# A change to a kernel

A Trainium2 kernel in Tile. Each change is traced through the code before it is run; then its result is given, and at the end why.

## The inputs

From the reference program:

~~~python
D_MODEL = 2048
BATCH = 1
SEQ = 256
DEPTH = 1
CONV_WIDTH = 4
CHUNK = 64
N_BRANCH = 3
BRANCH_WIDTH = D_MODEL // 2
LRU_WIDTH = BRANCH_WIDTH
LRU_BLOCKS = 16
LRU_BLOCK_DIM = LRU_WIDTH // LRU_BLOCKS
LRU_C = 8.0
GLA_HEADS = 4
GLA_DK = D_MODEL // 16
GLA_DV = BRANCH_WIDTH // GLA_HEADS
GLA_LOWRANK = 16
GLA_TAU = 16.0
DN_HEADS = 8
DN_DK = D_MODEL // 16
DN_DV = BRANCH_WIDTH // DN_HEADS
D_FF = 4 * D_MODEL
DEEPNORM_ALPHA = (2.0 * DEPTH) ** 0.25
DEEPNORM_BETA = (8.0 * DEPTH) ** -0.25
LN_EPS = 1e-5
NORM_EPS = 1e-6
IN_SPLITS = (
    LRU_WIDTH,
    LRU_WIDTH,
    GLA_HEADS * GLA_DK,
    GLA_HEADS * GLA_DK,
    GLA_HEADS * GLA_DV,
    GLA_LOWRANK,
    GLA_HEADS * GLA_DV,
    DN_HEADS * (2 * DN_DK + DN_DV),
    DN_HEADS,
    DN_HEADS,
    DN_HEADS * DN_DV,
    N_BRANCH * D_MODEL,
)
D_IN = sum(IN_SPLITS)
kernel_name = 'hybrid_rglru_gla_gdn_deepnorm'
_first_inputs = setup_inputs
_narrow_inputs = setup_inputs
~~~

The reference program's inputs, by name, type and shape:

~~~text
x: float32 [1, 256, 2048]
w_in: float32 [1, 2048, 15392]
lru_conv_w: float32 [1, 4, 1024]
lru_conv_b: float32 [1, 1024]
lru_wa: float32 [1, 16, 64, 64]
lru_ba: float32 [1, 1024]
lru_wi: float32 [1, 16, 64, 64]
lru_bi: float32 [1, 1024]
lru_lambda: float32 [1, 1024]
gla_wa2: float32 [1, 16, 512]
gla_ba2: float32 [1, 512]
gla_norm_g: float32 [1, 256]
dn_conv_w: float32 [1, 4, 3072]
dn_a_log: float32 [1, 8]
dn_dt_bias: float32 [1, 8]
dn_norm_g: float32 [1, 128]
w_branch: float32 [1, 3, 1024, 2048]
b_gate: float32 [1, 3, 2048]
w_out: float32 [1, 2048, 2048]
ln1_g: float32 [1, 2048]
ln1_b: float32 [1, 2048]
mlp_w1: float32 [1, 2048, 8192]
mlp_b1: float32 [1, 8192]
mlp_w2: float32 [1, 8192, 2048]
mlp_b2: float32 [1, 2048]
ln2_g: float32 [1, 2048]
ln2_b: float32 [1, 2048]
~~~

## The kernel

This version passes the check below. Parts that the changes do not touch are left out, as marked.

~~~python
from contextlib import ExitStack
import concourse.bass as bass
import concourse.tile as tile
from concourse import mybir
from concourse._compat import with_exitstack
F32 = mybir.dt.float32
F32R = mybir.dt.float32r
U32 = mybir.dt.uint32
AF = mybir.ActivationFunctionType
ALU = mybir.AluOpType
P = 128
D = 2048
T = 256
KT = D // P
NT = T // P
FF = 4 * D
W = D // 2
ALPHA = 2.0 ** 0.25
LN_EPS = 1e-5
NORM_EPS = 1e-6
GELU_C = 0.7978845608028654
C_LRU_W = 0
C_LRU_B = C_LRU_W + 32
C_LRU_BA = C_LRU_B + 8
C_LRU_BI = C_LRU_BA + 8
C_DN_W = C_LRU_BI + 8
C_BA2 = C_DN_W + 96
C_GLA_G = C_BA2 + 4
C_DN_G = C_GLA_G + 2
C_BG = C_DN_G + 1
# ... lines 31 to 33 left out
C_DTB = C_BB1 + 16
C_SGN = C_DTB + 1
NPAR = C_SGN + 1
K_ID = 0
K_U = 128
K_SL = 256
K_GM = 384
K_M1 = 512
K_M2 = 640
K_ONE = 768
K_SCAN = 896
NCON = K_SCAN + 256
L_LAM = 0
L_ALOG = 8
NLAT = 9
R_ALR = 0
R_B = 32
R_A = 64
@with_exitstack
def trunk_kernel(ctx, tc, xw, xtok, par, lat, con, wab, wa2, wB, wV, wBr, wO, w1, w2a, w2b, rows, out):
    nc = tc.nc
    ve, sc, te, gp = nc.vector, nc.scalar, nc.tensor, nc.gpsimd
    const = ctx.enter_context(tc.tile_pool(name="const", bufs=1))
    big = ctx.enter_context(tc.tile_pool(name="big", bufs=1))
    wp = ctx.enter_context(tc.tile_pool(name="wp", bufs=3))
    b4 = ctx.enter_context(tc.tile_pool(name="b4", bufs=23))
    sm = ctx.enter_context(tc.tile_pool(name="sm", bufs=3))
    ps = ctx.enter_context(tc.tile_pool(name="ps", bufs=4, space=bass.MemoryType.PSUM))
    dr = ctx.enter_context(tc.tile_pool(name="dr", bufs=2, space=bass.MemoryType.DRAM))
    def mm_tile(name):
        return ps.tile([P, 512], F32, tag="mm", name=name)
    def mx_tile(name):
        return ps.tile([P, 512], F32, tag="mx", name=name)
    def b4_tile(name, shape, dt=F32):
        return b4.tile(shape, dt, tag="b4", name=name)
    def t2_tile(name, shape, dt=F32):
        return sm.tile(shape, dt, tag="t2", name=name, bufs=8)
    def t1_tile(name, shape, dt=F32):
        return sm.tile(shape, dt, tag="t1", name=name, bufs=6)
    def split(raw, hi, lo):
        i1 = sc.copy(hi, raw)
        i2 = ve.tensor_tensor(lo, raw, hi.bitcast(F32), ALU.subtract)
        return i1, i2
    xh = [big.tile([P, 8, T], F32R, tag="xh", name=f"xh{i}", bufs=2) for i in range(2)]
    xl = [big.tile([P, 8, T], F32R, tag="xl", name=f"xl{i}", bufs=2) for i in range(2)]
    class Job:
        def __init__(self, src, nk, mm, evac):
            self.src, self.nk, self.mm, self.evac = src, nk, mm, evac
    def load(job):
        job.raw = wp.tile([P, job.nk, P], F32, tag="raw", name="raw")
        nc.sync.dma_start(job.raw, job.src)
    def prep(job, keep=False):
        job.hi, job.lo = [], []
        for a in range(0, job.nk, 8):
            if keep:
                hi, lo = b4_tile("hik", [P, 8, P], F32R), b4_tile("lok", [P, 8, P], F32R)
            else:
                hi = wp.tile([P, 8, P], F32R, tag="hi", name="hi")
                lo = wp.tile([P, 8, P], F32R, tag="lo", name="lo")
            split(job.raw[:, a:a + 8, :], hi, lo)
            job.hi.append(hi)
            job.lo.append(lo)
    def mmB(acc, job, rh, rl, part, start, stop):
        hi, lo = job.hi[part], job.lo[part]
        for k in range(8):
            te.matmul(acc, lhsT=hi[:, k, :], rhs=rh[:, k, :], start=start and k == 0, stop=False)
            te.matmul(acc, lhsT=hi[:, k, :], rhs=rl[:, k, :], start=False, stop=False)
        for k in range(8):
            te.matmul(acc, lhsT=lo[:, k, :], rhs=rh[:, k, :], start=False, stop=stop and k == 7)
    def jobB(src, evac, rh=None, rl=None):
        rh, rl = rh or xh, rl or xl
        job = Job(src, 8 * len(rh), None, None)
        def mm():
            acc = mm_tile("accB")
            n = len(rh)
            for i in range(n):
                mmB(acc[:, :T], job, rh[i], rl[i], i, i == 0, i == n - 1)
            evac(acc[:, :T])
        job.mm = mm
        return job
    live = []
    def pump(dve, act):
        for gen in list(live):
            while dve > 0 and act > 0:
                try:
                    c = next(gen)
                except StopIteration:
                    live.remove(gen)
                    break
                if c is None:
                    break
                dve -= c[0]
                act -= c[1]
    def finish():
        while live:
            pump(1e9, 1e9)
    G0 = 4
    acc0 = [mx_tile("acc0") for _ in range(G0)]
    raws = []
    for k in range(KT):
        raw = b4_tile("raw0", [P, T + G0 * P])
        nc.sync.dma_start(raw, xw[:, k, :])
        raws.append(raw)
    pt = const.tile([P, NPAR], F32, name="pt")
    nc.sync.dma_start(pt, par)
    for k in range(KT):
        raw = raws[k]
        h, l = t2_tile("hi0", [P, G0, P], F32R), t2_tile("lo0", [P, G0, P], F32R)
        wv = raw[:, T:].rearrange("p (g c) -> p g c", c=P)
        kh, kl = xh[k // 8][:, k % 8, :], xl[k // 8][:, k % 8, :]
        sc.copy(h, wv)
        sc.copy(kh, raw[:, :T])
        ve.tensor_tensor(kl, raw[:, :T], kh.bitcast(F32), ALU.subtract)
        ve.tensor_tensor(l, wv, h.bitcast(F32), ALU.subtract)
        for i in range(G0):
            o = acc0[i][:, :T]
            te.matmul(o, lhsT=h[:, i, :], rhs=kh, start=k == 0, stop=False)
            te.matmul(o, lhsT=h[:, i, :], rhs=kl, start=False, stop=False)
            te.matmul(o, lhsT=l[:, i, :], rhs=kh, start=False, stop=k == KT - 1)
    ct = const.tile([P, NCON], F32, name="ct")
    lt = const.tile([P, NLAT], F32, name="lt")
    wa2_sb = const.tile([16, 512], F32, name="wa2_sb")
    wab_sb = [b4_tile(f"wab{i}", [P, 8, P]) for i in range(2)]
    def load_consts():
        nc.sync.dma_start(ct, con)
        nc.sync.dma_start(lt, lat)
        nc.sync.dma_start(wa2_sb, wa2)
        ve.tensor_copy(SLr, SL)
        ve.tensor_copy(ONEr, ONE)
    def load_wab():
        for i in range(2):
            nc.sync.dma_start(wab_sb[i], wab[:, 8 * i:8 * i + 8, :])
    ident = ct[:, K_ID:K_ID + P]
    U = ct[:, K_U:K_U + P]
    SL = ct[:, K_SL:K_SL + P]
    GM = ct[:, K_GM:K_GM + P].bitcast(U32)
    M1 = ct[:, K_M1:K_M1 + P]
    M2 = ct[:, K_M2:K_M2 + P]
    ONE = ct[:, K_ONE:K_ONE + P]
    SCAN = ct[:, K_SCAN:K_SCAN + 256]
    def col(c):
        return pt[:, c:c + 1]
    SLr = const.tile([P, P], F32R, name="SLr")
    ONEr = const.tile([P, P], F32R, name="ONEr")
    eps = const.tile([P, 4], F32, name="eps")
    gp.memset(eps[:, 0:1], 4 * NORM_EPS)
    gp.memset(eps[:, 1:2], NORM_EPS)
    gp.memset(eps[:, 2:3], 512 * NORM_EPS)
    gp.memset(eps[:, 3:4], LN_EPS)
    bgh = const.tile([P, 48], F32, name="bgh")
    ve.tensor_scalar(bgh, pt[:, C_BG:C_BG + 48], 0.5, None, ALU.mult)
    g4 = const.tile([P, 3], F32, name="g4")
    ve.tensor_scalar(g4, pt[:, C_GLA_G:C_GLA_G + 3], 0.25, None, ALU.mult)
    zs = const.tile([P, T], F32, name="zs")
    gtok = const.tile([P, NT, 8], F32, name="gtok")
    btok = const.tile([P, NT, 8], F32, name="btok")
    egr0 = const.tile([P, 8], F32, name="egr0")
    egc1 = const.tile([P, 8], F32, name="egc1")
    negc1 = const.tile([P, 8], F32, name="negc1")
    sp8 = const.tile([P, 8], F32, name="sp8")
    gk = []
    def evac_small(acc):
        ve.tensor_scalar(zs, acc, col(C_DTB), col(C_SGN), ALU.add, ALU.mult)
        live.append(gen_small())
    def gen_small():
        zg = b4_tile("zg", [P, 4, T])
# ... lines 200 to 216 left out
        lw = sm.tile([P, 5, 8], F32, tag="lw", name="lw", bufs=1)
        ve.tensor_copy(lz, zs)
        ve.tensor_copy(lw[:, 0, :], lt[:, L_LAM:L_LAM + 8])
        sets = [(zg, ge, gu, gr), (lz, le, lu, lr), (lw[:, 0, :], lw[:, 1, :], lw[:, 2, :], lw[:, 3, :])]
        for z, e, u, r in sets:
            ve.scalar_tensor_tensor(e, z, -1.0, z, ALU.mult, ALU.max)
        for z, e, u, r in sets:
            sc.activation(e, e, AF.Exp, scale=-1.0)
        acol = sm.tile([P, 1], F32, tag="acol", name="acol", bufs=1)
        sc.activation(acol, lt[:, L_ALOG:L_ALOG + 1], AF.Exp)
        ve.tensor_copy(lw[:, 4, :], lw[:, 1, :])
        for z, e, u, r in sets:
            ve.tensor_scalar(u, e, 1.0, None, ALU.add)
            ve.scalar_tensor_tensor(e, u, 1.0, e, ALU.subtract, ALU.subtract)
        for z, e, u, r in sets:
            sc.activation(u, u, AF.Ln)
        for z, e, u, r in sets:
            sc.activation(r, u, AF.Exp, scale=-1.0)
        yield (3, 3)
        for z, e, u, r in sets[::-1]:
            ve.tensor_tensor(e, e, r, ALU.mult)
            ve.tensor_tensor(u, u, e, ALU.subtract)
            if z is not zg and z is not lz:
                ve.tensor_tensor(u, u, lw[:, 4, :], ALU.min)
            ve.scalar_tensor_tensor(z, z, 0.0, u, ALU.min, ALU.subtract)
        yield (4.5, 0)
        ve.tensor_scalar(sp8, lw[:, 0, :], 8.0, None, ALU.mult)
        gk.append(zg)
        wt = lr
        sc.activation(wt, lz, AF.Exp)
        ve.tensor_scalar(wt[R_A:R_A + 32, :], lz[R_A:R_A + 32, :], acol[R_A:R_A + 32, :], None, ALU.mult)
        yield None
        p = mx_tile("p_bg")
        for tt in range(NT):
            te.transpose(p[:, tt * P:(tt + 1) * P], wt[:, tt * P:(tt + 1) * P], ident)
        pv = p[:, :T].rearrange("p (t c) -> p t c", c=P)
        ve.tensor_copy(btok, pv[:, :, R_B:R_B + 8])
        ve.tensor_copy(gtok, pv[:, :, R_A:R_A + 8])
        yield None
        p2 = mx_tile("p_gc")
        te.matmul(p2[:, 0:8], lhsT=SL, rhs=gtok[:, 0, :], start=True, stop=True)
        te.matmul(p2[:, 8:16], lhsT=U, rhs=gtok[:, 1, :], start=True, stop=True)
        sc.activation(egr0, p2[:, 0:8], AF.Exp)
        sc.activation(egc1, p2[:, 8:16], AF.Exp)
        ve.tensor_scalar(negc1, egc1, -1.0, None, ALU.mult)
        yield (1.5, 1.5)
        for h in range(4):
            ve.tensor_tensor_scan(ge[:, h, :], SCAN, zg[:, h, :], 0.0, ALU.mult, ALU.add)
        yield (1.6, 0)
        sc.activation(gu, ge, AF.Exp, scale=1.0 / 16)
        sc.activation(gr, ge, AF.Exp, scale=-1.0 / 16)
        gev = ge.rearrange("p h (c t) -> p (h c) t", t=64)
        zgv = zg.rearrange("p h (c t) -> p (h c) t", t=64)
        ve.tensor_tensor(zgv, gev[:, :, 63:64].to_broadcast([P, 16, 64]), gev, ALU.subtract)
        sc.activation(zg, zg, AF.Exp, scale=1.0 / 16)
        gla["eb"], gla["enb"], gla["ekd"] = gu, gr, zg
        yield (1.2, 3)
    def to_branch(src, hi, lo):
        sc.copy(hi, src)
        ve.tensor_tensor(lo, src, hi.bitcast(F32), ALU.subtract)
    yh = {}
    yl = {}
    def y_alloc(b):
        yh[b] = [b4_tile(f"yh{b}_{i}", [P, 4, T], F32R) for i in range(2)]
        yl[b] = [b4_tile(f"yl{b}_{i}", [P, 4, T], F32R) for i in range(2)]
    lru = {}
    def conv(acc, dst, c0, bias=None):
        if bias is None:
            sc.activation(dst, acc, AF.Copy, scale=col(c0 + 3))
        else:
            sc.activation(dst, acc, AF.Identity, scale=col(c0 + 3), bias=bias)
        for s in range(1, 4):
            ve.scalar_tensor_tensor(dst[:, s:], acc[:, :T - s], col(c0 + 3 - s), dst[:, s:], ALU.mult, ALU.add)
    def evac_lru_x(k):
        def f(acc):
            if k % 4 == 0:
                lru["xc", k // 4] = b4_tile("xc", [P, 4, T])
            conv(acc, lru["xc", k // 4][:, k % 4, :], C_LRU_W + 4 * k, col(C_LRU_B + k))
        return f
    def evac_lru_y(k):
        def f(acc):
            if k % 4 == 0:
                lru["y", k // 4] = b4_tile("yb", [P, 4, T])
            sc.copy(lru["y", k // 4][:, k % 4, :], acc)
            if k % 4 == 3:
                live.append(gen_lru(k // 4))
        return f
    def gen_lru(hf):
        xc, yb = lru["xc", hf], lru["y", hf]
        R = b4_tile("lruR", [P, 4, T])
        I = b4_tile("lruI", [P, 4, T])
        A = b4_tile("lruA", [P, 4, T])
        H = b4_tile("lruH", [P, 4, T])
        yield None
        for j in range(4):
# ... lines 312 to 317 left out
            yield (0, 1)
        sc.activation(H, yb, AF.Square)
        ve.tensor_scalar(H, H, 0.044715, 1.0, ALU.mult, ALU.add)
        yield (.6, 1)
        ve.tensor_tensor(H, H, yb, ALU.mult)
        yield (1.1, 0)
        sc.activation(H, H, AF.Tanh, scale=GELU_C)
# ... lines 325 to 328 left out
        for j in range(4):
            k = 4 * hf + j
            sc.activation(A[:, j, :], R[:, j, :], AF.Exp, scale=sp8[:, k:k + 1])
            sc.activation(R[:, j, :], R[:, j, :], AF.Tanh, scale=sp8[:, k:k + 1])
        sc.activation(I, A, AF.Square)
        yield (0, 4)
        ve.scalar_tensor_tensor(R, I, 1.0, R, ALU.add, ALU.mult)
        sc.activation(R, R, AF.Sqrt, scale=-1.0)
# ... lines 337 to 350 left out
    def evac_gla_q(h):
        def f(acc):
            if h == 0:
                gla["qe"] = b4_tile("qe", [P, 4, T])
            ve.scalar_tensor_tensor(gla["qe"][:, h, :], acc, P ** -0.5, gla["eb"][:, h, :], ALU.mult, ALU.mult)
        return f
    def evac_gla_k(h):
        def f(acc):
            if h == 0:
                gla["ke"] = b4_tile("ke", [P, 4, T])
                gla["kd"] = b4_tile("kd", [P, 4, T])
            ve.tensor_tensor(gla["ke"][:, h, :], acc, gla["enb"][:, h, :], ALU.mult)
            ve.tensor_tensor(gla["kd"][:, h, :], acc, gla["ekd"][:, h, :], ALU.mult)
        return f
    def silu2(acc, dst, use_act=True):
        t = t1_tile("th", [P, T])
        sc.activation(t, acc, AF.Tanh, scale=0.5)
        ve.scalar_tensor_tensor(dst, t, 1.0, acc, ALU.add, ALU.mult)
    def evac_gla_r(k):
        def f(acc):
            if k % 4 == 0:
                gla["r", k // 4] = b4_tile("rr", [P, 4, T])
            silu2(acc, gla["r", k // 4][:, k % 4, :])
            if k == 7:
                live.append(gen_gla())
        return f
    def jobs_gla_v():
        gla["v"] = {}
        accs = {}
        jobs = []
        for nh in range(2):
            for kg in range(4):
                job = Job(wV[nh, kg], 16, None, None)
                def mm(job=job, nh=nh, kg=kg):
                    if kg == 0:
                        accs[nh] = [mm_tile("accV") for _ in range(NT)]
                    for k4 in range(4):
                        k = 4 * kg + k4
                        hi = job.hi[k4 // 2].rearrange("p k c -> p (k c)")[:, (k4 % 2) * 512:(k4 % 2) * 512 + 512]
                        lo = job.lo[k4 // 2].rearrange("p k c -> p (k c)")[:, (k4 % 2) * 512:(k4 % 2) * 512 + 512]
                        for tt in range(NT):
                            sh = xh[k // 8][:, k % 8, tt * P:(tt + 1) * P]
                            sl = xl[k // 8][:, k % 8, tt * P:(tt + 1) * P]
                            te.matmul(accs[nh][tt], lhsT=sh, rhs=hi, start=k == 0, stop=False)
                            te.matmul(accs[nh][tt], lhsT=sl, rhs=hi, start=False, stop=False)
                            te.matmul(accs[nh][tt], lhsT=sh, rhs=lo, start=False, stop=k == KT - 1)
                    if kg == 3:
                        for tt in range(NT):
                            if nh == 0:
                                gla["v"][tt] = b4_tile(f"v{tt}", [P, 4, 256])
                            (sc.copy if tt else ve.tensor_copy)(
                                gla["v"][tt].rearrange("p h c -> p (h c)")[:, nh * 512:(nh + 1) * 512], accs[nh][tt])
                job.mm = mm
                jobs.append(job)
        return jobs
    def gen_gla():
        yield None
        qe, ke, kd, eb = gla["qe"], gla["ke"], gla["kd"], gla["eb"]
        ss = sm.tile([P, NT, 4], F32, tag="gss", name="gss", bufs=1)
        rs = sm.tile([P, NT, 4], F32, tag="grs", name="grs", bufs=1)
# ... lines 411 to 413 left out
        for tt in range(NT):
# ... lines 415 to 417 left out
            kt[tt] = t2_tile("kdt", [P, 4, P])
            sc.copy(kt[tt].rearrange("p h c -> p (h c)"), p)
            p = mx_tile("p_att")
            for h in range(4):
# ... lines 422 to 430 left out
        SS = [b4_tile(f"gS{c}", [P, 4, 256]) for c in range(3)]
        for hp in range(2):
            S = {c + 1: SS[c][:, 2 * hp:2 * hp + 2, :] for c in range(3)}
            for c in range(3):
# ... lines 435 to 440 left out
                for j in range(2):
                    h = 2 * hp + j
                    if c == 0:
                        sc.copy(S[1][:, j, :], p[:, j * T:(j + 1) * T])
                    else:
                        ve.scalar_tensor_tensor(S[c + 1][:, j, :], S[c][:, j, :],
                                                eb[:, h, 64 * c + 63:64 * c + 64], p[:, j * T:(j + 1) * T],
# ... lines 448 to 450 left out
        for hp in range(2):
            S = {c + 1: SS[c][:, 2 * hp:2 * hp + 2, :] for c in range(3)}
            for tt in range(NT):
# ... lines 454 to 469 left out
                for j in range(2):
                    h = 2 * hp + j
                    junk = t1_tile("junk", [P, T])
                    sc.activation(junk, p[:, j * T:(j + 1) * T], AF.Square, accum_out=ss[:, tt, h:h + 1])
                ve.tensor_copy(o[tt].rearrange("p h c -> p (h c)")[:, hp * 512:(hp + 1) * 512], p)
                yield (.6, 1)
        sc.activation(rs, ss, AF.Ln, scale=1.0 / 256, bias=eps[:, 1:2])
        sc.activation(rs, rs, AF.Exp, scale=-0.5)
# ... lines 478 to 481 left out
            yield (.6, 0)
        yield None
        for h in range(4):
            p = mx_tile("p_got")
            for a in range(2):
                for tt in range(NT):
                    te.transpose(p[:, a * T + tt * P:a * T + (tt + 1) * P], o[tt][:, h, a * P:(a + 1) * P], ident)
            for a in range(2):
                k = 2 * h + a
                y = t1_tile("yg", [P, T])
                ve.scalar_tensor_tensor(y, p[:, a * T:(a + 1) * T], g4[:, a:a + 1], gla["r", k // 4][:, k % 4, :],
                                        ALU.mult, ALU.mult)
                to_branch(y, yh[1][k // 4][:, k % 4, :], yl[1][k // 4][:, k % 4, :])
            yield (1.8, .9)
    dn = {"qk": {}, "z": {}, "v": {}}
    def evac_dn(kind, h):
        def f(acc):
            k = {"q": 0, "k": 8, "v": 16}[kind] + h
            c = t1_tile("cv", [P, T])
            conv(acc, c, C_DN_W + 4 * k)
            if kind == "v":
                if h == 0:
                    for tt in range(NT):
                        dn["v"][tt] = b4_tile(f"dv{tt}", [P, 8, P])
                if h % 4 == 0:
                    dn["vc"] = b4_tile("vc", [P, 4, T])
                silu2(c, dn["vc"][:, h % 4, :])
                if h % 4 == 3:
                    live.append(gen_dn_v(h // 4, dn["vc"]))
            else:
                if kind == "k" and h % 2 == 0:
                    dn["qk"][h // 2] = b4_tile(f"qk{h // 2}", [P, 2, 2, T])
                silu2(c, dn["qk"][h // 2][:, h % 2, 0 if kind == "k" else 1, :])
                if kind == "q" and h % 4 == 3:
                    live.append(gen_dn_norm(h // 4))
        return f
    def gen_dn_v(g, vc):
        yield None
        for jp in range(2):
            p = mx_tile("p_v")
            for j in range(2):
                for tt in range(NT):
                    te.transpose(p[:, tt * T + j * P:tt * T + j * P + P], vc[:, 2 * jp + j, tt * P:(tt + 1) * P], ident)
            h = 4 * g + 2 * jp
            for tt in range(NT):
                sc.copy(dn["v"][tt].rearrange("p h c -> p (h c)")[:, h * P:(h + 2) * P], p[:, tt * T:(tt + 1) * T])
            yield (0, 1)
        if g == 1:
            live.append(gen_dn())
    def evac_dn_z(k):
        def f(acc):
            if k % 4 == 0:
                dn["z"][k // 4] = b4_tile("dz", [P, 4, T])
            silu2(acc, dn["z"][k // 4][:, k % 4, :])
        return f
    def gen_dn_norm(g):
        rn = {}
        sq = {}
        for h in range(4 * g, 4 * g + 4):
            v = dn["qk"][h // 2][:, h % 2, :, :].rearrange("p a t -> p (a t)")
            s = t2_tile("sq", [P, 512])
            sq[h] = t2_tile("sqh", [P, 512], F32R), t2_tile("sql", [P, 512], F32R)
            sc.activation(s, v, AF.Square)
            split(s, *sq[h])
            yield (.6, 1.3)
            if h % 2 == 0:
                continue
            yield None
            rn[h // 2] = b4_tile("rn", [P, 2, 512])
            for j in range(2):
                p = mx_tile("p_ss")
                te.matmul(p, lhsT=ONEr, rhs=sq[h - 1 + j][0], start=True, stop=False)
                te.matmul(p, lhsT=ONEr, rhs=sq[h - 1 + j][1], start=False, stop=True)
                sc.activation(rn[h // 2][:, j, :], p, AF.Ln, bias=eps[:, 0:1])
                yield (0, .7)
        for hp in (2 * g, 2 * g + 1):
            sc.activation(rn[hp], rn[hp], AF.Exp, scale=-0.5)
            yield (0, 1)
            v = dn["qk"][hp].rearrange("p h a t -> p h (a t)")
            ve.tensor_tensor(v, v, rn[hp], ALU.mult)
            yield (1.1, 0)
    def gen_dn():
        def qkv(h):
            return dn["qk"][h // 2][:, h % 2, :, :]
        ss = sm.tile([P, NT, 8], F32, tag="dss", name="dss", bufs=1)
        rs = sm.tile([P, NT, 8], F32, tag="drs", name="drs", bufs=1)
        o = {}
        quad = lambda p: p.rearrange("p (h c) -> p h c", c=P)
        for tt in range(NT):
            tok = slice(tt * P, (tt + 1) * P)
            M = b4_tile("dM", [P, 8, P])
            PT = b4_tile("dPT", [P, 8, P])
            for g in range(2):
                gu = t2_tile("gU", [P, 4, P])
                ve.tensor_tensor(gu, U.unsqueeze(1).to_broadcast([P, 4, P]),
                                 gtok[:, tt, 4 * g:4 * g + 4].unsqueeze(2).to_broadcast([P, 4, P]), ALU.mult)
                gh, gl = t2_tile("gUh", [P, 4, P], F32R), t2_tile("gUl", [P, 4, P], F32R)
                split(gu, gh, gl)
                yield (1.3, .6)
                yield None
# ... lines 582 to 584 left out
                E = t2_tile("E", [P, 4, P])
                sc.activation(E.rearrange("p h c -> p (h c)"), p, AF.Exp)
                EU = t2_tile("EU", [P, 4, P])
                gp.tensor_tensor(EU, E, U.unsqueeze(1).to_broadcast([P, 4, P]), ALU.mult)
                yield (0, .7)
                for jp in range(2):
# ... lines 591 to 598 left out
                                                E[:, 2 * jp + j, :], ALU.mult, ALU.mult)
                        ve.tensor_tensor(PT[:, h, :], p[:, j * T + P:(j + 1) * T], EU[:, 2 * jp + j, :], ALU.mult)
                    yield (1, 0)
            md = dr.tile([P, 8, 32], F32, tag="md", name="md")
            mb = b4_tile("mb", [32, 32, 32])
            for b in range(4):
                r = slice(32 * b, 32 * b + 32)
                nc.gpsimd.dma_start(md[r], M[r, :, r])
            for b in range(4):
                nc.gpsimd.dma_start(mb[8 * b:8 * b + 8], md[32 * b:32 * b + 32].rearrange("j h i -> h j i"))
            X = b4_tile("X", [32, 32, 32])
            tmp = t1_tile("tmp", [32, 256])
            gp.memset(X, 0.0)
            gp.memset(X.rearrange("p a b -> p (a b)")[:, 0:1024:33], 1.0)
            yield None
            yield None
            for i in range(31, 0, -1):
                n = 32 - i
                tv = tmp[:, 0:i * n].rearrange("p (a b) -> p a b", b=n)
                ve.tensor_tensor(tv, mb[:, 0:i, i:i + 1].to_broadcast([32, i, n]),
                                 X[:, i:i + 1, i:32].to_broadcast([32, i, n]), ALU.mult)
                ve.tensor_tensor(X[:, 0:i, i:32], X[:, 0:i, i:32], tv, ALU.subtract)
                yield (.5, 0)
            ve.tensor_copy(mb, X.rearrange("p j c -> p c j"))
            dd = []
            for src, nm in ((X, "xd"), (mb, "xtd")):
                t = dr.tile([32, 8, 4, 32], F32, tag=nm, name=nm)
                for b in range(4):
                    nc.gpsimd.dma_start(t[:, :, b, :].rearrange("j h i -> h j i"), src[8 * b:8 * b + 8])
                dd.append(t)
            Dt = b4_tile("dD", [P, 8, P])
            DT = b4_tile("dDT", [P, 8, P])
            for t, dst in zip(dd, (Dt, DT)):
                gp.memset(dst, 0.0)
                for b in range(4):
                    r = slice(32 * b, 32 * b + 32)
                    nc.gpsimd.dma_start(dst[r, :, r], t[:, :, b, :])
            yield (1, 0)
            yield None
            yield None
            q1 = {}
            for g in range(2):
                p = mx_tile("p_i1")
                for j in range(4):
                    te.matmul(p[:, j * P:(j + 1) * P], lhsT=M[:, 4 * g + j, :], rhs=DT[:, 4 * g + j, :],
                              start=True, stop=True)
                q1[g] = t2_tile("q1", [P, 4, P])
                ve.tensor_tensor(q1[g], quad(p), M1.unsqueeze(1).to_broadcast([P, 4, P]), ALU.mult)
                yield (.7, 0)
            yield None
            for g in range(2):
                hs = slice(4 * g, 4 * g + 4)
                p = mx_tile("p_i2")
                for j in range(4):
                    te.matmul(p[:, j * P:(j + 1) * P], lhsT=q1[g][:, j, :], rhs=Dt[:, 4 * g + j, :],
                              start=True, stop=True)
                ve.tensor_tensor(Dt[:, hs, :], Dt[:, hs, :], quad(p), ALU.subtract)
                yield (.7, 0)
            yield None
            lo_, up = slice(0, 64), slice(64, 128)
            for g in range(2):
                hs = slice(4 * g, 4 * g + 4)
                p = mx_tile("p_dt")
                for j in range(4):
                    te.transpose(p[lo_, j * P:j * P + 64], Dt[lo_, 4 * g + j, lo_], ident[lo_, lo_])
                sc.copy(DT[lo_, hs, lo_], quad(p)[lo_, :, lo_])
                yield (0, .4)
            yield None
# ... lines 667 to 669 left out
                    te.matmul(p[up, j * P:j * P + 64], lhsT=M[lo_, 4 * g + j, up], rhs=DT[lo_, 4 * g + j, lo_],
                              start=True, stop=True)
                q1[g] = t2_tile("q2", [P, 4, P])
                ve.tensor_copy(q1[g][up, :, lo_], quad(p)[up, :, lo_])
                yield (.4, 0)
            yield None
            for g in range(2):
                hs = slice(4 * g, 4 * g + 4)
                p = mx_tile("p_i4")
                for j in range(4):
                    te.matmul(p[lo_, j * P:j * P + 64], lhsT=q1[g][up, j, lo_], rhs=Dt[up, 4 * g + j, up],
                              start=True, stop=True)
                sc.activation(Dt[lo_, hs, up], quad(p)[lo_, :, lo_], AF.Copy, scale=-1.0)
                yield (0, .4)
            vt = dn["v"][tt]
            if tt == 0:
                kg = b4_tile("kg", [P, 8, P])
                for g in range(2):
                    p = mx_tile("p_kt")
                    for j in range(4):
                        te.transpose(p[:, j * P:(j + 1) * P], qkv(4 * g + j)[:, 0, 0:P], ident)
                    ve.tensor_tensor(kg[:, 4 * g:4 * g + 4, :], p.rearrange("p (h c) -> p h c", c=P),
                                     egr0[:, 4 * g:4 * g + 4].unsqueeze(2).to_broadcast([P, 4, P]), ALU.mult)
                    yield (.7, 0)
                S = b4_tile("dS", [P, 8, P])
            o[tt] = b4_tile("do", [P, 8, P])
            if tt == 1:
                for g in range(2):
                    hs = slice(4 * g, 4 * g + 4)
# ... lines 699 to 726 left out
            for g in range(2):
# ... lines 728 to 733 left out
                if tt == 0:
                    sc.copy(ov, p)
                    p = mx_tile("p_S")
                    for j in range(4):
                        te.matmul(p[:, j * P:(j + 1) * P], lhsT=kg[:, 4 * g + j, :], rhs=vn[g][:, j, :],
                                  start=True, stop=True)
                    sc.copy(S[:, hs, :].rearrange("p h c -> p (h c)"), p)
                    yield (0, 1.2)
                else:
                    ve.tensor_tensor(ov, ov, p, ALU.add)
                    yield (.6, 0)
                for j in range(4):
                    h = 4 * g + j
                    junk = t1_tile("junk", [P, T])
                    sc.activation(junk[:, :P], o[tt][:, h, :], AF.Square, accum_out=ss[:, tt, h:h + 1])
                yield (0, 1.2)
        sc.activation(rs, ss, AF.Ln, scale=1.0 / P, bias=eps[:, 2:3])
        sc.activation(rs, rs, AF.Exp, scale=-0.5)
        y_alloc(2)
        for tt in range(NT):
            ve.tensor_tensor(o[tt], o[tt], rs[:, tt, :].unsqueeze(2).to_broadcast([P, 8, P]), ALU.mult)
            yield (1.1, 0)
        yield None
        for hp in range(4):
            p = mx_tile("p_dot")
            for j in range(2):
                for tt in range(NT):
                    te.transpose(p[:, j * T + tt * P:j * T + (tt + 1) * P], o[tt][:, 2 * hp + j, :], ident)
            for j in range(2):
                k = 2 * hp + j
                y = t1_tile("yg", [P, T])
                ve.scalar_tensor_tensor(y, p[:, j * T:(j + 1) * T], g4[:, 2:3], dn["z"][k // 4][:, k % 4, :],
                                        ALU.mult, ALU.mult)
                to_branch(y, yh[2][k // 4][:, k % 4, :], yl[2][k // 4][:, k % 4, :])
# ... lines 768 to 770 left out
    def evac_gate(b, d):
        def f(acc):
            t = t1_tile("gate", [P, T])
            sc.activation(t, acc, AF.Tanh, scale=0.5, bias=bgh[:, b * 16 + d:b * 16 + d + 1])
            gates[b, d] = t
        return f
    gates = {}
    def evac_branch(b, d):
        def f(acc):
            i, j = d // 4, d % 4
            if b == 0 and d == 0:
                mg.extend(b4_tile(f"mg{a}", [P, 4, T]) for a in range(4))
            m = mg[i][:, j, :]
            t = gates.pop((b, d))
            if b == 0:
                ve.scalar_tensor_tensor(m, t, 1.0, acc, ALU.add, ALU.mult)
                return
            u = t1_tile("gb", [P, T])
            ve.scalar_tensor_tensor(u, t, 1.0, acc, ALU.add, ALU.mult)
            gp.tensor_tensor(m, m, u, ALU.add)
            if b == 2 and j == 3:
                mh.append(b4_tile(f"mh{i}", [P, 4, T], F32R))
                ml.append(b4_tile(f"ml{i}", [P, 4, T], F32R))
                to_branch(mg[i], mh[i], ml[i])
# ... lines 795 to 797 left out
    def jobs_out():
        accs = {}
        jobs = []
        for cb in range(4):
            for kg in range(4):
                job = Job(wO[cb, kg], 16, None, None)
                def mm(job=job, cb=cb, kg=kg):
                    pieces = [(0, 512)] if cb < 3 else [(0, 256), (256, 512)]
                    if kg == 0:
                        for a, b in pieces:
                            for tt in range(NT):
                                accs[cb, a, tt] = mm_tile("accO")
                    def one(k4, a, b, tt):
                        k = 4 * kg + k4
                        o = (k4 % 2) * 512
                        hi = job.hi[k4 // 2].rearrange("p k c -> p (k c)")[:, o + a:o + b]
                        lo = job.lo[k4 // 2].rearrange("p k c -> p (k c)")[:, o + a:o + b]
                        sh = mh[k // 4][:, k % 4, tt * P:(tt + 1) * P]
                        sl = ml[k // 4][:, k % 4, tt * P:(tt + 1) * P]
                        t = accs[cb, a, tt][:, :b - a]
                        te.matmul(t, lhsT=sh, rhs=hi, start=k == 0, stop=False)
                        te.matmul(t, lhsT=sl, rhs=hi, start=False, stop=False)
                        te.matmul(t, lhsT=sh, rhs=lo, start=False, stop=k == KT - 1)
                    def done(a, b, tt):
                        v = xt[tt, cb // 2][:, (cb % 2) * 512 + a:(cb % 2) * 512 + b]
                        ve.scalar_tensor_tensor(v, v, ALPHA, accs[cb, a, tt][:, :b - a], ALU.mult, ALU.add)
                        for c in range(a, b, 256):
                            ve.bn_stats(st[tt][:, 2 * cb + c // 256, :], v[:, c - a:c - a + 256])
                    if kg < 3:
                        for k4 in range(4):
                            for a, b in pieces:
                                for tt in range(NT):
                                    one(k4, a, b, tt)
                    else:
                        for tt in range(NT):
                            for a, b in pieces:
                                for k4 in range(4):
                                    one(k4, a, b, tt)
                                done(a, b, tt)
                job.mm = mm
                jobs.append(job)
        return jobs
    mv_ins = {}
    def norm_stats(tt):
        mv = sm.tile([P, 5], F32, tag="mv", name="mv", bufs=2)
        mv_ins[tt] = ve.bn_aggr(mv[:, 0:2], st[tt].rearrange("p a b -> p (a b)"))
        sc.activation(mv[:, 2:3], mv[:, 1:2], AF.Sqrt, bias=eps[:, 3:4])
        ve.reciprocal(mv[:, 3:4], mv[:, 2:3])
        ve.scalar_tensor_tensor(mv[:, 4:5], mv[:, 0:1], -1.0, mv[:, 3:4], ALU.mult, ALU.mult)
        return mv
    jobs = []
    evac_small(acc0[0][:, :T])
    for k in range(G0 - 1):
        evac_lru_x(k)(acc0[1 + k][:, :T])
    for hf in range(2):
        for k in range(4):
            if 4 * hf + k >= G0 - 1:
                jobs.append(jobB(wB[1 + 4 * hf + k], evac_lru_x(4 * hf + k)))
        for k in range(4):
            jobs.append(jobB(wB[9 + 4 * hf + k], evac_lru_y(4 * hf + k)))
    for h in range(4):
        jobs.append(jobB(wB[17 + h], evac_gla_q(h)))
    for h in range(4):
        jobs.append(jobB(wB[21 + h], evac_gla_k(h)))
    jobs += jobs_gla_v()
    for k in range(8):
        jobs.append(jobB(wB[25 + k], evac_gla_r(k)))
    for h in range(8):
        jobs.append(jobB(wB[33 + 8 + h], evac_dn("k", h)))
        jobs.append(jobB(wB[33 + h], evac_dn("q", h)))
    for h in range(8):
        jobs.append(jobB(wB[33 + 16 + h], evac_dn("v", h)))
    def job_branch(b, d):
        job = Job(wBr[b, d], 8, None, None)
        def mm():
            acc = mm_tile("accB")
            for i in range(2):
                for k in range(4):
                    te.matmul(acc[:, :T], lhsT=job.hi[0][:, 4 * i + k, :], rhs=yh[b][i][:, k, :],
                              start=i == 0 and k == 0, stop=False)
                    te.matmul(acc[:, :T], lhsT=job.hi[0][:, 4 * i + k, :], rhs=yl[b][i][:, k, :],
                              start=False, stop=False)
                    te.matmul(acc[:, :T], lhsT=job.lo[0][:, 4 * i + k, :], rhs=yh[b][i][:, k, :],
                              start=False, stop=i == 1 and k == 3)
            evac_branch(b, d)(acc[:, :T])
        job.mm = mm
        return job
    for b in range(3):
        for d in range(16):
            jobs.append(jobB(wB[65 + b * 16 + d], evac_gate(b, d)))
            jobs.append(job_branch(b, d))
        if b == 0:
            for k in range(8):
                jobs.append(jobB(wB[57 + k], evac_dn_z(k)))
    n_mix = len(jobs)
    jobs += jobs_out()
    def run_jobs(js, hooks=()):
        for i, job in enumerate(js):
            for nxt in js[i:i + 2]:
                if not hasattr(nxt, "raw"):
                    load(nxt)
                    getattr(nxt, "prep", lambda: prep(nxt))()
            if i in hooks:
                hooks[i]()
            job.mm()
            if job.nk == 16:
                pump(2.0, 2.2)
            else:
                pump(0.6, 1.0)
    def before_out():
        finish()
        dummy = sm.tile([P, 1], F32, tag="dummy", name="dummy", bufs=1)
        sc.activation(dummy, mg[3][:, 3, 0:1], AF.Sqrt, scale=0.0, bias=eps[:, 3:4])
        for tt in range(NT):
            st[tt] = sm.tile([P, 8, 6], F32, tag="bn", name="bn", bufs=2)
            for i in range(2):
                xt[tt, i] = b4_tile(f"xt{tt}{i}", [P, 1024])
                nc.sync.dma_start(xt[tt, i], xtok[tt * P:(tt + 1) * P, i * 1024:(i + 1) * 1024])
    x1h = [big.tile([P, 8, T], F32R, tag="xh", name=f"x1h{i}", bufs=2) for i in range(2)]
    x1l = [big.tile([P, 8, T], F32R, tag="xl", name=f"x1l{i}", bufs=2) for i in range(2)]
    h = []
    def evac_h(c):
        def f(acc):
            if c % 4 == 0:
                h.append(b4_tile(f"h{c // 4}", [P, 4, T]))
            t = t1_tile("hr", [P, T])
            sc.activation(t, acc, AF.Relu, bias=col(C_B1 + c))
            gp.tensor_tensor(h[c // 4][:, c % 4, :], t, t, ALU.mult)
        return f
    G = 3
    js = [jobB(w1[c], evac_h(c), x1h, x1l) for c in range(FF // P)]
    def prep_first():
        live.append(gen_first())
    def gen_first():
        for a, job in enumerate(js[:G]):
            load(job)
            job.hk, job.lk = [], []
            for i in range(2):
                n, mk = (4, t2_tile) if (a, i) == (0, 0) else (8, b4_tile)
                for c in range(8 * i, 8 * i + 8, n):
                    hi, lo = mk("hi1", [P, n, P], F32R), mk("lo1", [P, n, P], F32R)
                    split(job.raw[:, c:c + n, :], hi, lo)
                    job.hk += [hi[:, k, :] for k in range(n)]
                    job.lk += [lo[:, k, :] for k in range(n)]
                    yield (.15 * n, .12 * n)
    run_jobs(jobs, {0: load_consts, 1: load_wab, n_mix - 31: finish, n_mix: before_out, n_mix + 8: prep_first, n_mix + 15: finish})
    mv = [norm_stats(tt) for tt in range(NT)]
    acc = [mm_tile("accH") for _ in range(G)]
    for q in range(4):
        for tt in range(NT):
            v = xt[tt, q // 2][:, (q % 2) * 512:(q % 2) * 512 + 512]
            if tt == 0 and q == 0:
                ve.tensor_scalar(v, v, mv[tt][:, 0:1], mv[tt][:, 3:4], ALU.subtract, ALU.mult)
            else:
                sc.activation(v, v, AF.Identity, scale=mv[tt][:, 3:4], bias=mv[tt][:, 4:5])
        for kp in range(2):
            p = mx_tile("p_x1")
            for a in range(2):
                k = 4 * q + 2 * kp + a
                for tt in range(NT):
                    te.transpose(p[:, a * T + tt * P:a * T + (tt + 1) * P],
                                 xt[tt, q // 2][:, (k % 8) * P:(k % 8 + 1) * P], ident)
            for a in range(2):
                k = 4 * q + 2 * kp + a
                t = t1_tile("x1t", [P, T])
                if k % 4 == 3:
                    sc.activation(t, p[:, a * T:(a + 1) * T], AF.Identity, scale=col(C_G1 + k), bias=col(C_BB1 + k))
                else:
                    ve.tensor_scalar(t, p[:, a * T:(a + 1) * T], col(C_G1 + k), col(C_BB1 + k), ALU.mult, ALU.add)
                i_act, i_dve = split(t, x1h[k // 8][:, k % 8, :], x1l[k // 8][:, k % 8, :])
            for a in range(2):
                k = 4 * q + 2 * kp + a
# ... lines 970 to 982 left out
    def row(i, nm):
        t = []
        for j in range(2):
            r = b4_tile(f"{nm}{j}", [P, 1024])
            nc.gpsimd.dma_start(r, rows[i:i + 1, j * 1024:(j + 1) * 1024].to_broadcast([P, 1024]))
            t.append(r)
        return t
    def gen_res():
        g, b = row(0, "r_g1"), row(1, "r_b1")
        for tt in range(NT):
# ... lines 993 to 998 left out
        for tt in range(NT):
            for i in range(2):
                ve.scalar_tensor_tensor(xt[tt, i], xt[tt, i], ALPHA, b2[i], ALU.mult, ALU.add)
                yield (1.1, 0)
    live.append(gen_res())
    NK2 = FF // P
    def prep_m2(job, kper):
        prep(job, job.keep)
        job.h = {}
        n, mk = (4, b4_tile) if job.keep else (2, t2_tile)
        for k in range(job.k0, job.k0 + kper, n):
            hh, hl = mk("hh", [P, n, T], F32R), mk("hl", [P, n, T], F32R)
            split(h[k // 4][:, k % 4:k % 4 + n, :], hh, hl)
            for a in range(n):
                job.h[k + a] = hh[:, a, :], hl[:, a, :]
    NDEF = 2
    late = []
    def finals(tt, m):
        for i in range(2):
            for c in range(2):
                cs = slice(c * 512, (c + 1) * 512)
                v = xt[tt, i][:, cs]
                eng = nc.sync
                if i == 0 and c < tt:
                    sc.activation(v, v, AF.Identity, scale=m[:, 3:4], bias=m[:, 4:5])
                    gp.tensor_tensor(v, v, rb["g"][i][:, cs], ALU.mult)
                    gp.tensor_tensor(v, v, rb["b"][i][:, cs], ALU.add)
                    eng = nc.scalar
                else:
                    with ExitStack() as behind:
                        if (tt, i, c) == (0, 1, 1):
                            behind.enter_context(tc.issue_after(mv_ins[1].ins))
                        ve.scalar_tensor_tensor(v, v, m[:, 0:1], rb["g"][i][:, cs], ALU.subtract, ALU.mult)
                        ve.scalar_tensor_tensor(v, v, m[:, 3:4], rb["b"][i][:, cs], ALU.mult, ALU.add)
                eng.dma_start(out[tt * P:(tt + 1) * P, i * 1024 + c * 512:i * 1024 + (c + 1) * 512], v)
    def jobs_m2(src, c0, ncol, pieces, mk):
        kper = 2048 // ncol
        accs = {}
        jobs = []
        def done(a, b, tt):
            v = xt[tt, c0 // 1024][:, c0 % 1024 + a:c0 % 1024 + b]
            ve.tensor_tensor(v, accs[a, tt][:, :b - a], v, ALU.add)
            for c in range(c0 + a, c0 + b, 256):
                ve.bn_stats(st[tt][:, c // 256, :], xt[tt, c0 // 1024][:, c % 1024:c % 1024 + 256])
        def gen_done():
            for a, b in pieces:
                for tt in range(NT):
                    done(a, b, tt)
                    yield (1.3, 0)
        for kg in range(NK2 // kper):
            job = Job(src[kg], 16, None, None)
            job.k0 = kg * kper
            job.keep = c0 + ncol == D and kg >= NK2 // kper - NDEF
            job.prep = lambda job=job: prep_m2(job, kper)
            def mm(job=job, kg=kg):
                if kg == 0:
                    for a, b in pieces:
                        for tt in range(NT):
                            accs[a, tt] = mk("accM")
                def one(kk, a, b, tt):
                    k = job.k0 + kk
                    o = kk * ncol
                    hi = job.hi[o // 1024].rearrange("p k c -> p (k c)")[:, o % 1024 + a:o % 1024 + b]
                    lo = job.lo[o // 1024].rearrange("p k c -> p (k c)")[:, o % 1024 + a:o % 1024 + b]
                    sh, sl = [t[:, tt * P:(tt + 1) * P] for t in job.h[k]]
                    t = accs[a, tt][:, :b - a]
                    te.matmul(t, lhsT=sh, rhs=hi, start=k == 0, stop=False)
                    te.matmul(t, lhsT=sl, rhs=hi, start=False, stop=False)
                    te.matmul(t, lhsT=sh, rhs=lo, start=False, stop=k == NK2 - 1)
                last = kg == NK2 // kper - 1
                if c0 + ncol == D and kg >= NK2 // kper - NDEF:
                    for a, b in pieces:
                        for kk in range(kper):
                            one(kk, a, b, 0)
                    late.append(one)
                    if last:
                        for a, b in pieces:
                            done(a, b, 0)
                        m0 = norm_stats(0)
                        for a, b in pieces:
                            for f in late:
                                for kk in range(kper):
                                    f(kk, a, b, 1)
                            done(a, b, 1)
                        m1 = norm_stats(1)
                        finals(0, m0)
                        finals(1, m1)
                    return
                for kk in range(kper):
                    for a, b in pieces:
                        for tt in range(NT):
                            one(kk, a, b, tt)
                if last:
                    live.append(gen_done())
            job.mm = mm
            jobs.append(job)
        return jobs
    def new_stats():
        for tt in range(NT):
            st[tt] = sm.tile([P, 8, 6], F32, tag="bn", name="bn", bufs=2)
# ... lines 1099 to 1104 left out
def lay_out(inputs):
# ... lines 1106 to 1109 left out
    def tiles(w):
        k, n = w.shape
        return np.ascontiguousarray(w.reshape(k // P, P, n // P, P).transpose(2, 1, 0, 3))
    def blocks(w, nk, nc_):
        k, n = w.shape
        return np.ascontiguousarray(
            w.reshape(k // P // nk, nk, P, n // nc_, nc_).transpose(3, 0, 2, 1, 4)
        ).reshape(n // nc_, k // P // nk, P, 16, P)
# ... lines 1118 to 1125 left out
    small[:, R_A:R_A + 8] = da
    wB = np.concatenate([tiles(t) for t in (small, lx, ly, gq, gk, gr, qkv, dz, gl)], 0)
    wBr = np.stack([tiles(f["w_branch"][b]) for b in range(3)], 0)
    def ch(v):
        return v.reshape(-1, P).T
    def cw(v):
        return v.reshape(4, -1, P).transpose(2, 1, 0).reshape(P, -1)
    par = z((P, NPAR), np.float32)
    def put(c, v):
        par[:, c:c + v.shape[1]] = v
# ... lines 1136 to 1170 left out
    return dict(
        xw=np.ascontiguousarray(np.concatenate(
            [x.T.reshape(KT, P, T).transpose(1, 0, 2)] + [wB[t] for t in range(4)], 2)),
        xtok=np.ascontiguousarray(x), par=par, lat=lat, con=con, wab=wab,
        wa2=np.ascontiguousarray(f["gla_wa2"]), wB=wB, wV=blocks(gv, 4, 512), wBr=wBr,
        wO=blocks(f["w_out"], 4, 512), w1=tiles(f["mlp_w1"]), w2a=blocks(f["mlp_w2"][:, :1024], 2, 1024)[0],
        w2b=blocks(f["mlp_w2"][:, 1024:], 4, 512), rows=rows)
def kernel(**inputs):
# ... lines 1179 to 1182 left out
    for name, a in lay_out(inputs).items():
        arrays[f"in_{name}_dram"] = a
        args[name] = nc.dram_tensor(f"in_{name}_dram", a.shape, mybir.dt.from_np(a.dtype), kind="ExternalInput").ap()
    args["out"] = nc.dram_tensor("out_0_dram", (T, D), F32, kind="ExternalOutput").ap()
# ... lines 1187 to 1191 left out
~~~

## The check

Each version is built for the chip and then run in the instruction-level simulator with its race detector on. The run must end, and the outputs must be finite and agree with the reference within bounds. A version can fail by a data race, a semaphore race, a deadlock, NaN or inf, wrong values, a read of memory that it has not written, or a refusal by the build. The simulator fills memory that was never written with NaN and refuses most reads of bytes that still belong to an earlier tile. Tile gives a tile its slot at its first write; tiles of one tag take their slots in the order in which the code first writes them, while other ready work may be reordered; a deadlock over slots is found when the kernel is built.

## Change 1, to the kernel above

~~~diff
--- before.py
+++ after.py
@@ -132,7 +132,9 @@
     raws = []
     for k in range(KT):
         raw = b4_tile("raw0", [P, T + G0 * P])
-        nc.sync.dma_start(raw, xw[:, k, :])
+        for c in ((0, T + P, T + G0 * P) if k == 0 else (0, T + G0 * P))[:-1]:
+            e = T + P if k == 0 and c == 0 else T + G0 * P
+            nc.sync.dma_start(raw[:, c:e], xw[:, k, c:e])
         raws.append(raw)
     pt = const.tile([P, NPAR], F32, name="pt")
     nc.sync.dma_start(pt, par)
@@ -141,10 +143,12 @@
         h, l = t2_tile("hi0", [P, G0, P], F32R), t2_tile("lo0", [P, G0, P], F32R)
         wv = raw[:, T:].rearrange("p (g c) -> p g c", c=P)
         kh, kl = xh[k // 8][:, k % 8, :], xl[k // 8][:, k % 8, :]
-        sc.copy(h, wv)
-        sc.copy(kh, raw[:, :T])
-        ve.tensor_tensor(kl, raw[:, :T], kh.bitcast(F32), ALU.subtract)
-        ve.tensor_tensor(l, wv, h.bitcast(F32), ALU.subtract)
+        split(raw[:, :T], kh, kl)
+        if k == 0:
+            split(wv[:, 0:1], h[:, 0:1], l[:, 0:1])
+            split(wv[:, 1:], h[:, 1:], l[:, 1:])
+        else:
+            split(wv, h, l)
         for i in range(G0):
             o = acc0[i][:, :T]
             te.matmul(o, lhsT=h[:, i, :], rhs=kh, start=k == 0, stop=False)
@@ -252,6 +256,7 @@
         pv = p[:, :T].rearrange("p (t c) -> p t c", c=P)
         ve.tensor_copy(btok, pv[:, :, R_B:R_B + 8])
         ve.tensor_copy(gtok, pv[:, :, R_A:R_A + 8])
+        yield None
         yield None
         p2 = mx_tile("p_gc")
         te.matmul(p2[:, 0:8], lhsT=SL, rhs=gtok[:, 0, :], start=True, stop=True)
@@ -610,8 +615,8 @@
             tmp = t1_tile("tmp", [32, 256])
             gp.memset(X, 0.0)
             gp.memset(X.rearrange("p a b -> p (a b)")[:, 0:1024:33], 1.0)
-            yield None
-            yield None
+            for _ in range(4):
+                yield None
             for i in range(31, 0, -1):
                 n = 32 - i
                 tv = tmp[:, 0:i * n].rearrange("p (a b) -> p a b", b=n)
@@ -634,8 +639,8 @@
                     r = slice(32 * b, 32 * b + 32)
                     nc.gpsimd.dma_start(dst[r, :, r], t[:, :, b, :])
             yield (1, 0)
-            yield None
-            yield None
+            for _ in range(4):
+                yield None
             q1 = {}
             for g in range(2):
                 p = mx_tile("p_i1")
@@ -747,6 +752,8 @@
                     junk = t1_tile("junk", [P, T])
                     sc.activation(junk[:, :P], o[tt][:, h, :], AF.Square, accum_out=ss[:, tt, h:h + 1])
                 yield (0, 1.2)
+        while 1 not in dn["z"]:
+            yield None
         sc.activation(rs, ss, AF.Ln, scale=1.0 / P, bias=eps[:, 2:3])
         sc.activation(rs, rs, AF.Exp, scale=-0.5)
         y_alloc(2)
@@ -855,6 +862,11 @@
                 jobs.append(jobB(wB[1 + 4 * hf + k], evac_lru_x(4 * hf + k)))
         for k in range(4):
             jobs.append(jobB(wB[9 + 4 * hf + k], evac_lru_y(4 * hf + k)))
+    for h in range(8):
+        jobs.append(jobB(wB[33 + 8 + h], evac_dn("k", h)))
+        jobs.append(jobB(wB[33 + h], evac_dn("q", h)))
+    for h in range(8):
+        jobs.append(jobB(wB[33 + 16 + h], evac_dn("v", h)))
     for h in range(4):
         jobs.append(jobB(wB[17 + h], evac_gla_q(h)))
     for h in range(4):
@@ -862,11 +874,8 @@
     jobs += jobs_gla_v()
     for k in range(8):
         jobs.append(jobB(wB[25 + k], evac_gla_r(k)))
-    for h in range(8):
-        jobs.append(jobB(wB[33 + 8 + h], evac_dn("k", h)))
-        jobs.append(jobB(wB[33 + h], evac_dn("q", h)))
-    for h in range(8):
-        jobs.append(jobB(wB[33 + 16 + h], evac_dn("v", h)))
+    for k in range(8):
+        jobs.append(jobB(wB[57 + k], evac_dn_z(k)))
     def job_branch(b, d):
         job = Job(wBr[b, d], 8, None, None)
         def mm():
@@ -886,9 +895,6 @@
         for d in range(16):
             jobs.append(jobB(wB[65 + b * 16 + d], evac_gate(b, d)))
             jobs.append(job_branch(b, d))
-        if b == 0:
-            for k in range(8):
-                jobs.append(jobB(wB[57 + k], evac_dn_z(k)))
     n_mix = len(jobs)
     jobs += jobs_out()
     def run_jobs(js, hooks=()):
@@ -946,7 +952,7 @@
     for q in range(4):
         for tt in range(NT):
             v = xt[tt, q // 2][:, (q % 2) * 512:(q % 2) * 512 + 512]
-            if tt == 0 and q == 0:
+            if q == 0:
                 ve.tensor_scalar(v, v, mv[tt][:, 0:1], mv[tt][:, 3:4], ALU.subtract, ALU.mult)
             else:
                 sc.activation(v, v, AF.Identity, scale=mv[tt][:, 3:4], bias=mv[tt][:, 4:5])
~~~

### Trace

**Step 1, the hunks in order.**
- Loads: `raw` for k = 0 (tag "b4") arrives in two DMAs, for k > 0 in one.
- First split: the same four results through `split`, and for k = 0 in two column parts of `h`, `l` (tag "t2").
- `gen_small`: one more `yield None` before "p_gc" (tag "mx").
- `gen_dn`: two waits of two `yield None` become four, before the 31-trip loop and before "p_i1".
- `gen_dn`: `while 1 not in dn["z"]` before the final scaling and `y_alloc(2)`.
- Jobs: delta-net k/q/v move ahead of GLA q/k/v/r; the eight `evac_dn_z` jobs move ahead of branch 0. Tag "b4" (23 slots) is affected.
- Tail: `q == 0` for both tt uses VectorE on `xt`, with `mv[tt]`.

**Step 2, loads.** For k = 0 the tuple is (0, 384, 768)[:-1], so c = 0 with e = 384, then c = 384 with e = 768. For k = 1 and k = 15 it is (0,), with e = 768. All 768 columns are written once. Closed by `e = T + P if k == 0 and c == 0 else T + G0 * P`.

**Step 3, split.** `wv[:, 0:1]` is [P, 1, 128], raw columns 256..383, all in the first DMA; `wv[:, 1:]` is [P, 3, 128], columns 384..767. `h` and `l` get groups 0 and 1..3 before the matmuls of i = 0..3. The operands are SBUF F32/F32R as before. Nothing is lost.

**Step 4, tail.** `ve.tensor_scalar(v, v, mv[tt][:, 0:1], mv[tt][:, 3:4], ...)` gives (v − mean)·rstd. Columns 0 and 3 are written by `bn_aggr` and `reciprocal` in `norm_stats(1)`. Same value as the ScalarE form.

**Step 5, job numbers.** LRU takes 0..12, delta k/q 13..28, delta v 29..36, GLA q 37..40, GLA k 41..44, GLA v 45..52, GLA r 53..60, dz 61..68, branch 0 69..100, branch 1 101..132, branch 2 133..164. `n_mix` stays 165, and the `finish` hook at 134 still precedes `job_branch(2, 0)`. `evac_gla_q` at 37 needs `gla["eb"]`; `gen_small` has run since job 0, so one extra pump does no harm.

**Step 6, can `gen_dn` read dz early?** `dn["z"][1]` appears at job 65, but its last plane only at 68. The soonest course: pump 65 leaves the while and spends 1.1 + 1.1; pump 66 meets `yield None`; pump 67 does hp 0 and perhaps 1; hp 3 comes no sooner than pump 68, after `evac_dn_z(7)`. No early read there.

**Step 7, pace of `gen_dn`.** `gen_dn_v(1)` enters at 36, so `gen_dn` starts at pump 38. Pumps 38..41 build M and PT; 42..45 are the four None; 46..53 the 31 trips (four of 0.5 per pump, which uses the whole 2.0); Dt and DT come at pump 53; 54..57 None; i1 58, i2 59, dt 60, q2 61, i4 and kg 62. The end of tt = 0 follows, some four pumps (lines 699-733 are partly left out). tt = 1 begins near 66, and its `mb` and `X` are written near 70.
`gen_gla` is appended only at job 60 (`if k == 7`), behind `gen_dn` in `live`. Pump 60 only reaches its `yield None`. After that it gets what `gen_dn` leaves.

**Step 8, "b4" slots, a count of tiles whose last access is still to come.** After LRU: yh[0] and yl[0] hold 4 (needed until job 100); eb, enb, ekd 3. Delta: qk 4, dv 2. GLA: qe, ke, kd; enb and ekd end at job 44. v0, v1 are written at job 48, r0 at 53, r1 at 57.
At pump 60: 4 + eb 1 + qk 4 + dv 2 + M, PT, Dt, DT 4 + qe, ke, kd 3 + v 2 + r 2 = 22. Job 61 adds dz0: 23, just full. q2 in pump 61 ends M and DT: 21.
Then kg gives 22; Dt and dv0 have their last reads before do0 and dS are written, so do0 makes 21 and dS 22 with ke and kd still counted; `gen_gla` may have finished with ke and kd, as it has had three leftover pumps by then, 61 to 63. Whether its attention tiles are b4 is in left-out lines.

**Step 9, suppose that point is passed: what of job 70?** Take ke and kd as gone and GLA's later tiles as none. Held: y0 4, eb, qe, v 2, r 2, dz 2 = 12; qk 4, dv1, dS, do0 = 7; total 19. tt = 1 adds M and PT: 21. `job_branch(0, 0)` first writes mg0: 22 (mg1..mg3 are first written at d = 4, 8, 12). In `gen_dn`, mb is 23 and X is the 24th.
Can something be freed without X? y0 is read by all 16 branch-0 jobs, and those from d = 4 write mg1, later in tag order. eb, qe, v, r end only in `gen_gla`, which must write `SS` (3 b4 tiles) and yh[1]/yl[1] (4). do0, M, PT need the inverse that comes from X; the last reads of qk and dS are in matmuls whose mx tiles come behind those of the inverse in tag order. dz waits for the final delta output. Every holder waits for a later tile of the same tag.

**Step 10, could GLA be over before job 70?** Its tail alone is four pieces of (1.8, .9), after the state and output loops. From pump 61 to 69 it receives leftovers near 1.2, some during tt 0's end, and 0.7 at the None pumps of 66 and 68. It cannot finish. Had it written SS, the count would be three higher. In the old order GLA was ahead in `live` by 24 jobs.

**Step 11, a second effect.** `job_branch(1, 0)` at 102 reads `yh[1]`, with no `finish` before 134. With `gen_dn` taking the VectorE budget first, `gen_gla` could also be late there. That depends on left-out yields and is only possible.

**Step 12, weighing.** Loads, splits, dz order and tail hold. The slot count of "b4" passes 23 with holders that all depend on later b4 tiles; this is met at build, before any value matters. The exact trip depends somewhat on left-out yields, but overlapping GLA, delta, y0, dz and mg exceeds the pool wherever it falls. The forecast is a slot deadlock found when the kernel is built.

Verdict before the run: it deadlocks (chance of passing: 20 in 100).

### Result

The version deadlocked.

~~~text
DeadlockException: Deadlock detected!
Tile dM_5149 (needed by I-5234, InstTensorScalarPtr from kernel.py::603) is waiting for a slot of tag 'b4' of pool 'b4' (bufs=23); all of that tag's slots are held by att_4725, att_4743, dS_4836, do_4837, dv1_2635, dz_4693, dz_5063, gS0_4914, gS1_4915, gu_529, qe_3217, qk0_1457, qk1_1765, qk2_2050, qk3_2350, rr_4128, rr_4406, v0_3885, v1_3887, yh0_0_1383, yh0_1_1384, yl0_0_1385, yl0_1_1386.
Tile p_kk_5389 (needed by I-5390, InstMatmult from kernel.py::599) is waiting for a slot of tag 'mx' of pool 'ps' (bufs=4); all of that tag's slots are held by p_kk_5231, p_kk_5238, p_kk_5382, p_upd_5313.
Tile accB_5711 (needed by I-5712, InstMatmult from kernel.py::99) is waiting for a slot of tag 'mm' of pool 'ps' (bufs=4); all of that tag's slots are held by accB_5406, accB_5532, accB_5577, accB_5675.
Tile hi_5772 (needed by I-5774, InstTensorCopy from kernel.py::74) is waiting for a slot of tag 'hi' (without tag= or offset=, a tile's tag is its name) of pool 'wp' (bufs=3); all of that tag's slots are held by hi_5667, hi_5671, hi_5707.
Tile raw_5915 (needed by I-5916, InstDMACopy from kernel.py::84) is waiting for a slot of tag 'raw' (without tag= or offset=, a tile's tag is its name) of pool 'wp' (bufs=3); all of that tag's slots are held by raw_5770, raw_5810, raw_5875.
If the tiles on a line above must be live at the same time, raise bufs= for their tag or give some of them another tag.
  line 1193, in kernel: with tile.TileContext(nc) as tc:
~~~

## Why change 1 failed

Another version passed the same check. Against the failing version (the hunks that bear on the fault; 10 others are left out):

~~~diff
--- before.py
+++ after.py
@@ -862,11 +864,6 @@
                 jobs.append(jobB(wB[1 + 4 * hf + k], evac_lru_x(4 * hf + k)))
         for k in range(4):
             jobs.append(jobB(wB[9 + 4 * hf + k], evac_lru_y(4 * hf + k)))
-    for h in range(8):
-        jobs.append(jobB(wB[33 + 8 + h], evac_dn("k", h)))
-        jobs.append(jobB(wB[33 + h], evac_dn("q", h)))
-    for h in range(8):
-        jobs.append(jobB(wB[33 + 16 + h], evac_dn("v", h)))
     for h in range(4):
         jobs.append(jobB(wB[17 + h], evac_gla_q(h)))
     for h in range(4):
@@ -874,8 +871,11 @@
     jobs += jobs_gla_v()
     for k in range(8):
         jobs.append(jobB(wB[25 + k], evac_gla_r(k)))
-    for k in range(8):
-        jobs.append(jobB(wB[57 + k], evac_dn_z(k)))
+    for h in range(8):
+        jobs.append(jobB(wB[33 + 8 + h], evac_dn("k", h)))
+        jobs.append(jobB(wB[33 + h], evac_dn("q", h)))
+    for h in range(8):
+        jobs.append(jobB(wB[33 + 16 + h], evac_dn("v", h)))
     def job_branch(b, d):
         job = Job(wBr[b, d], 8, None, None)
         def mm():
@@ -895,6 +895,9 @@
         for d in range(16):
             jobs.append(jobB(wB[65 + b * 16 + d], evac_gate(b, d)))
             jobs.append(job_branch(b, d))
+        if b == 0:
+            for k in range(8):
+                jobs.append(jobB(wB[57 + k], evac_dn_z(k)))
     n_mix = len(jobs)
     jobs += jobs_out()
     def run_jobs(js, hooks=()):
~~~

The pool `b4` has 23 slots. The change moves the delta-net jobs ahead of the GLA jobs and the `evac_dn_z` jobs ahead of branch 0. `gen_dn` therefore enters `live` before `gen_gla`, and both are unfinished when the second `dM` comes. The message lists yh0/yl0 4, gu, qe, v 2, rr 2, dz 2, which is 12. It adds qk 4, dv1, dS and do for 19, then att 2 and gS0, gS1 for 23. `dM_5149` is the 24th.

By the stated rule, tiles of one tag are first written in code order, so later b4 writes come after it. The qk, dv1, dS and do slots wait for the tt = 1 work that needs `dM`. The att, gS, v, qe and gu slots wait for GLA work; gS2 is absent from the holders, so likely it is still unwritten behind `dM`. The rr slots wait for the GLA output. The yh0/yl0 slots wait for branch 0, which must write `mg`. The dz slots wait for the delta output. The mx, mm, hi and raw lines are likely the stall spreading.

The repair puts `evac_dn` after `evac_gla_r` and `evac_dn_z` back after branch 0. GLA then leads in `live`, and dz is not held during branch 0. That cures the overlap.

On a chip. The build stops while the instructions are being ordered, so no program exists and nothing reaches a chip.

The trace in hindsight. Steps 8 to 10 decided it: two unfinished mixers, y0 and dz share 23 slots, and all holders need later b4 tiles. Step 9's base of 19 is exact.

Step 9 is false in "GLA's later tiles as none" and "X is the 24th". Two att tiles and gS0, gS1 were held, so 19 + 4 = 23 and the tt = 1 `dM` is the 24th, with no PT, mb, X or mg0 held. Step 10's "the count would be three higher" is also off for this point, as two of the three gS tiles were in.

Steps 9 and 10 rested on left-out lines for GLA's tiles and pace. The doubt of step 8, whether `gen_gla` has finished with ke and kd, is settled: neither is a holder. The late yh[1] of step 11 is not run here; the repaired version passes, with GLA ahead in `live`.

To carry over. When jobs that start generators are reordered, list the tiles of a shared tag that every unfinished generator, waiting output and pending branch holds at the new overlap, and check that some holder can end without a later tile of that tag.
